# A change to a kernel

A Trainium2 kernel in raw Bass. Each change is traced through the code before it is run; then its result is given, and at the end why.

## The inputs

From the reference program:

~~~python
D_MODEL = 1024
BATCH = 1
SEQ = 256
DEPTH = 2
N_MIXERS = 2
HEAD_DIM = 64
N_HEADS = D_MODEL // HEAD_DIM
N_RWKV = (DEPTH + 1) // 2
N_MOBA = DEPTH // 2
DECAY_LORA = max(32, int(round(1.8 * D_MODEL ** 0.5 / 32)) * 32)
AAA_LORA = max(32, int(round(1.8 * D_MODEL ** 0.5 / 32)) * 32)
GATE_LORA = max(32, int(round(0.6 * D_MODEL ** 0.8 / 32)) * 32)
GN_EPS = HEAD_DIM * 1e-5
MOBA_BLOCK = 256
MOBA_TOPK = 3
Q_CHUNK = 128
ROPE_THETA = 10000.0
D_FF = -(-8 * D_MODEL // (3 * 256)) * 256
ALPHA = (2 * DEPTH) ** 0.25
BETA = (8 * DEPTH) ** -0.25
LN_EPS = 1e-5
DEPTH_2 = 1
N_MEM = 256
CONV_CH = D_MODEL
CONV_WIDTH = 31
N_HEADS_2 = 8
HEAD_DIM_2 = D_MODEL // N_HEADS_2
ATTN_W = N_HEADS_2 * HEAD_DIM_2
IDX_HEADS = 8
IDX_DIM = 64
TOPK_MAX = 256
Q_BLOCK = 128
X_HEADS = 4
X_HEAD_DIM = 128
X_W = X_HEADS * X_HEAD_DIM
D_FF_2 = 4 * D_MODEL
EPS = 1e-6
IN_SIZES = (CONV_CH, CONV_CH, ATTN_W, ATTN_W, ATTN_W, IDX_HEADS * IDX_DIM, IDX_DIM, IDX_HEADS, D_MODEL, D_MODEL)
def setup_inputs(seed=0):
    out = dict(first_inputs(seed))
    for name, value in second_inputs(seed + 1).items():
        if name != "x":
            out[name + "_2"] = value
    return out
def setup_inputs(seed=0):
    import zlib
    import numpy as np
    out = dict(_drawn_inputs(seed))
    spreads = {}
    factors = {'rwkv_w1': 5.401,
     'rwkv_w2': 5.311,
     'rwkv_a0': 4.056,
     'rwkv_k_k': 5.147,
     'rwkv_k_a': 3.688,
     'rwkv_gn_g': 3.933,
     'rwkv_gn_b': 6.626,
     'norm_mix_g_2': 3.373,
     'b_gate_2': 8.0,
     'conv_b_2': 3.853,
     'conv_ln_g_2': 7.099,
     'conv_ln_b_2': 7.965,
     'norm_x_g_2': 8.0,
     'norm_mem_g_2': 8.0,
     'norm_ffn_g_2': 9.617,
     'norm_final_g_2': 8.093}
    for name, (base, spread) in spreads.items():
        noise = np.random.default_rng([zlib.crc32(name.encode()), seed]).standard_normal(out[name].shape)
        drawn = base * np.exp(spread * noise) if base else spread * noise
        out[name] = __import__('jax').numpy.asarray(drawn.astype(out[name].dtype))
    for name, factor in factors.items():
        out[name] = (out[name] * factor).astype(out[name].dtype)
    return out
~~~

## The kernel

This version passes the check below. Parts that the changes do not touch are left out, as marked.

~~~python
from contextlib import ExitStack
import numpy as np
import concourse.bass as bass
from concourse import mybir
F32 = mybir.dt.float32
F32R = mybir.dt.float32r
ALU = mybir.AluOpType
ACT = mybir.ActivationFunctionType
AX = mybir.AxisListType.X
C = 1024
T = 256
KT = 8
FF = 2816
FF2 = 4096
ALPHA = 4 ** 0.25
CDEC = float(np.exp(-0.5))
GN_EPS = 64e-5
LN_EPS = 1e-5
EPS = 1e-6
NEG = -1e30
TAKEN = -3e38
VECS = ['mu0', 'mu1', 'mu2', 'mu3', 'mu4', 'mu5', 'w0h', 'a0h', 'k_k', 'k_a', 'r_k',
        'mixg0', 'mixb0', 'ffng0', 'ffnb0', 'mixg1', 'mixb1', 'ffng1', 'ffnb1',
        'conv_b', 'cln_g', 'cln_b', 'nmix', 'nx', 'nmem', 'nffn', 'bgc', 'bga'] + [f'cw{i}' for i in range(31)]
# ... lines 25 to 31 stand in the diff
def constants():
    a = np.zeros((128, NCST), np.float32)
    p = np.arange(128)[:, None]
    f = np.arange(128)[None, :]
    def put(name, v):
        o, w = CST[name]
        a[:, o:o + w] = v
    put('ident', p == f)
    p64, f64 = p % 64, np.arange(64)[None, :]
    put('atm', np.concatenate([p64 < f64, p64 <= f64, p64 < f64, p64 <= f64], 1))
    put('eye64', p64 == f64)
    put('lvl', np.concatenate([((p64 >> (l + 1)) == (f64 >> (l + 1))) & ((p64 >> l) & 1 == 1) & ((f64 >> l) & 1 == 0) | (p64 == f64)
                               for l in range(4, 6)], 1))
    put('m16', ((f64 >> 4) == (p64 >> 4)) & (p64 < f64))
    put('blk', (f64 >> 4) == (p64 >> 4))
# ... lines 47 to 56 stand in the diff
    put('c01', ok)
# ... lines 58 to 64 stand in the diff
    return np.concatenate([((k // 16) == (m // 16)) & (k % 16 == r) for r in range(15)], 1).astype(np.float32)
class Own:
    def __init__(self, engine, sem):
        self.engine, self.sem, self.n = engine, sem, 0
    def __call__(self, inst):
        inst.then_inc(self.sem, 1)
        self.n += 1
    def done(self):
        self.engine.wait_ge(self.sem, self.n)
NW = 3
NLOW = 4096 + 2 * NW * 2048
NPA = NLOW + 18048
HVI = VECS.index('w0h') * 8
HVG = VECS.index('bgc') * 8
EARLY = ['lora', 'g1', 'v00', 'v01', 'v10', 'v11', 'k0', 'r0', 'k1', 'r1', 'k2', 'r2', 'k3', 'r3',
         'g2', 'gn', 'sel']
def ffn_names(f, n, units):
    out = []
    for j in range(n + 1):
        if j < n:
            out += [f'f{f}{u}{j}' for u in units]
        if j >= 1:
            out.append(f'f{f}d{j - 1}')
    return out
RING = (EARLY + ['wo0', 'wo1', 'wo2', 'wo3', 'mkA'] + ffn_names(0, 11, 'gu') + ['mkB']
        + ['mv0s', 'mv1s', 'ln1', 'mq0', 'mk0s', 'mq1', 'mk1s', 'mq2', 'mk2s', 'mv2s', 'mv3s', 'mq3', 'mk3s',
           'mo0', 'mo1', 'mo2', 'mo3', 'mvA'] + ffn_names(1, 11, 'gu') + ['mvB', 'ln3']
        + [f'c{u}{j}' for j in range(4) for u in 'ag'] + ['qi0', 'qi1', 'kiwi']
        + [f'q{j}' for j in range(4)] + [f'kk{j}' for j in range(4)] + ['va0', 'va1', 'vb0', 'vb1']
        + [f'gc{j}' for j in range(4)] + [f'ga{j}' for j in range(4)]
        + [f'ao{j}' for j in range(4)] + [f'co{j}' for j in range(4)] + [f'mx{j}' for j in range(4)]
        + ['xq0', 'xq1', 'xo0', 'xo1'] + ffn_names(2, 16, 'u') + ['nfin'])
MEMW = ['mkA', 'mkB', 'mvA', 'mvB']
RAW = EARLY + MEMW + ['ln1', 'ln3', 'kiwi', 'nfin']
SPLIT = [n for n in RING if n not in RAW]
W = {n: i for i, n in enumerate(SPLIT)}
PARTS = {'g2': 2, 'gn': 2, 'ln1': 2, 'ln3': 2, 'kiwi': 2}
# ... lines 102 to 110 left out
H_AT = {'y': 0, 'ln0': 4, 'ln1': 8, 'mo': 12, 'ln2': 16, 'nmix': 20, 'ao': 24, 'co': 28, 'mx': 32, 'nx': 36, 'xo': 52, 'nffn': 54}
CHAN = ['y', 'ln0', 'ln1', 'ln2', 'nmix', 'nx', 'nffn']
GAINS = {'y': (None, None), 'ln0': ('mixg0', 'mixb0'), 'ln1': ('ffng0', 'ffnb0'),
# ... lines 114 to 116 left out
def build(nc, a, out):
    ctx = ExitStack()
    with ctx:
# ... lines 120 to 123 left out
        with nc.sbuf_tensor("SL", [128, 2048], F32R) as SL, nc.sbuf_tensor("XH", [128, 2048], F32R) as XH:
            pass
        Sb = ctx.enter_context(nc.sbuf_tensor("Sb", [128, 2048], F32))
        Xb = ctx.enter_context(nc.sbuf_tensor("Xb", [128, 2048], F32))
        KX = ctx.enter_context(nc.sbuf_tensor("KX", [128, 4, 256], F32))
        VX = ctx.enter_context(nc.sbuf_tensor("VX", [128, 2, 512], F32))
        ST = ctx.enter_context(nc.sbuf_tensor("ST", [128, 512], F32))
        HV = ctx.enter_context(nc.sbuf_tensor("HV", [128, 32], F32))
        with nc.sbuf_tensor("PA", [128, NPA], F32) as PA:
# ... lines 133 to 138 left out
        with nc.sbuf_tensor("PF", [128, 2048], F32) as PF, nc.sbuf_tensor("HH", [128, 2, 512], F32R) as HH, \
                nc.sbuf_tensor("HL", [128, 2, 512], F32R) as HL:
            pass
        with nc.sbuf_tensor("PK", [128, 6384], F32), nc.sbuf_tensor("KL", [128, 2048], F32R) as KL:
            pass
        with nc.sbuf_tensor("PM", [128, 16000], F32), nc.sbuf_tensor("ML", [128, 2048], F32R) as ML:
            pass
        with nc.sbuf_tensor("PV", [128, 4608], F32), nc.sbuf_tensor("VS", [128, 4, 2048], F32R) as VS, \
                nc.sbuf_tensor("PN", [128, 1152], F32), nc.sbuf_tensor("VT", [128, 2, 2048], F32R) as VT:
            pass
        PH = ctx.enter_context(nc.sbuf_tensor("PH", [128, NPA - NLOW], F32))
        PS = [ctx.enter_context(nc.psum_tensor(f"PS{i}", [128, 512], F32)) for i in range(8)]
        def sem(n):
            return ctx.enter_context(nc.semaphore(n))
        s_vo, s_ao, s_go = sem("dve_own"), sem("act_own"), sem("pool_own")
        s_gb = sem("mix_gains_in")
        s_vec0, s_x1 = sem("mu_in"), sem("xT1_in")
        s_vec, s_x, s_mem, s_cst, s_p2, s_xres, s_out = (
            sem(n) for n in ("vec_in", "xT_in", "mem_in", "const_in", "w2a2_in", "x_in", "out_done"))
        s_ring = [sem(f"ring{i}_in") for i in range(5)]
        s_hi, s_lo, s_wdone = sem("w_hi"), sem("w_lo"), sem("w_used")
        s_mix, s_lora, s_low, s_vp, s_vv = (sem(n) for n in ("mixed", "lora_mm", "lora_out", "vproj_mm", "v_out"))
        s_vwh, s_vwl, s_xvh, s_xvl = (sem(n) for n in ("v_w_hi", "v_w_lo", "xv_hi", "xv_lo"))
        s_kr, s_dz, s_dt, s_mid, s_ee = (sem(n) for n in ("kr_mm", "decay_mm", "decay_tanh", "decay_mid", "decay_exp"))
        s_kq, s_nm, s_nr, s_rs_, s_gr, s_gk = (sem(n) for n in ("k_sq", "k_norm_mm", "k_norm", "r_out", "r_decayed", "k_decayed"))
        s_ks, s_yp, s_bm, s_bv = (sem(n) for n in ("k_scaled", "rk_out", "bonus_mm", "bonus_out"))
        s_mkv, s_mkvo, s_mt, s_mte = sem("mem_mm"), sem("mem_out"), sem("memT_mm"), sem("memT_out")
        s_at, s_ad, s_fm, s_gt, s_gta, s_gtg = (sem(n) for n in ("form_out", "form_unit", "form_mm", "gate_mm", "gate_out", "gate_pool"))
        s_tu, s_tua, s_iw, s_wt, s_ix, s_xz = (sem(n) for n in ("turn_mm", "turn_out", "inv_w_mm", "inv_w", "inv_xz_mm", "inv_xz"))
        s_rh, s_rr, s_sv, s_sa, s_st, s_ss = (sem(n) for n in ("rhs_mm", "rhs", "solve_mm", "solved", "state_mm", "state"))
        s_ou, s_yy, s_zero, s_ve = sem("y_mm"), sem("y_out"), sem("zeroed"), sem("v_by_head_in")
        s_g1, s_g2, s_g3, s_g4, s_yn = (sem(n) for n in ("gn_centred", "gn_sq", "gn_var", "gn_std", "y_normed"))
        s_sq, s_rv, s_rsd, s_rr_, s_nv, s_na = (sem(n) for n in ("rms_sq", "rms_var", "rms_std", "rms_rstd", "rms_out0", "rms_out1"))
        s_tr, s_tca, s_tcv, s_th, s_tl = (sem(n) for n in ("chan_mm", "chan_act", "chan_dve", "act_hi", "act_lo"))
        s_ho = sem("half_out_mm")
        s_nx, s_nq, s_nb = (sem(n) for n in ("k_sumsq", "k_rnorm_wide", "k_rnorm_mm"))
        s_ef, s_dx, s_dd, s_se, s_sn, s_zb, s_zt, s_xb = (sem(n) for n in (
            "block_form_mm", "block_masked", "blocks", "block_row_mm", "block_row", "block_inv", "block_turn_mm", "block_invT"))
        s_lv, s_ls, s_ln_, s_ly, s_lx, s_lh, s_h3v, s_h3g = (sem(n) for n in (
# ... lines 178 to 184 stand in the diff
        s_q2, s_kim, s_kia, s_im, s_rl, s_sx, s_sel = (sem(n) for n in (
            "qkv_out", "kiwi_mm", "kiwi_out", "index_mm", "index_relu", "index_score", "selected"))
        s_cm, s_cc, s_csq, s_cvm, s_crv, s_crs, s_cn, s_cs = (sem(n) for n in (
            "conv_mean_mm", "conv_centred", "conv_sq", "conv_var_mm", "conv_var", "conv_std", "conv_normed", "conv_silu"))
        s_gm, s_hx, s_qx, s_fin, s_qs = (sem(n) for n in ("mixed_gates", "h_sum", "cross_q", "final", "cross_q_small"))
        def cst(n):
            o, w = CST[n]
            return CB[:, o:o + w]
        def vec(n, k):
            i = VECS.index(n) * 8 + k
            return VB[:, i:i + 1]
        ident = cst('ident')
        def ring(name):
            return RG[:, SLOT[name], :]
        def landed(name):
            return s_ring[SLOT[name]], LANDED[name]
        FREED = {'lora': (s_lora, 2), 'g1': (s_lora, 4), 'v00': (s_vwl, 1), 'v01': (s_vwl, 2), 'v10': (s_vwl, 3), 'v11': (s_vwl, 4),
                 'mkA': (s_mkv, 2), 'mkB': (s_mkv, 4), 'mvA': (s_mkv, 6), 'mvB': (s_mkv, 8), 'g2': (s_gt, 4), 'gn': (s_gtg, 2), 'sel': (s_se, 10),
                 'ln1': (s_lh, 2), 'ln3': (s_sq, 8), 'kiwi': (s_kim, 1)}
        for j in range(4):
            FREED[f'k{j}'], FREED[f'r{j}'] = (s_kr, 2 * j + 1), (s_kr, 2 * j + 2)
        for n_, w_ in W.items():
            FREED[n_] = (s_lo, w_ + 1)
        H = Hb[:, :].rearrange("p (t c) -> p t c", t=2)
        S1 = Sb[:, :].rearrange("p (t c) -> p t c", t=2)
        XT = Xb[:, :].rearrange("p (k t) -> p k t", k=8)
        def area(base, o):
            def take(n):
                nonlocal o
                r = base[:, o:o + n]
                o += n
                return r
# ... lines 217 to 243 left out
        NS = [[Xb[:, 0:432], Xb[:, 432:864], Xb[:, 864:1232], Xb[:, 1232:1664], Hb[:, 0:496]],
# ... lines 245 to 266 left out
        GT_ = PA[:, 12288:14336].rearrange("p (h s w) -> p h s w", h=2, s=4)
        SQ = AR[:, 0, :, :, :].rearrange("p c s t -> p (c s t)")
        Xi = Hb[:, :].rearrange("p (h g n) -> p h g n", h=2, g=4)
        XZ = Sb[:, :].rearrange("p (g a n) -> p g a n", g=4, a=2)
        Xq, Zq = XZ[:, :, 0, :], XZ[:, :, 1, :]
        Wq = Xb[:, 1024:2048].rearrange("p (g n) -> p g n", g=4)
        BV1, GT1 = (w[:, 0:4, :].rearrange("p a t -> p (a t)").rearrange("p (h s w) -> p h s w", h=2, s=2) for w in (BE, KA))
        i4 = cst('eye64').unsqueeze(1).broadcast_to([128, 4, 64])
        atm = cst('atm').unsqueeze(1).broadcast_to([128, 2, 256])
        m16 = cst('m16').unsqueeze(1).broadcast_to([128, 8, 64])
        blk = cst('blk').rearrange("p (b r) -> p b r", b=4).unsqueeze(1).broadcast_to([128, 4, 4, 16])
        eye16 = cst('eye16').unsqueeze(1).broadcast_to([128, 16, 16])
        def row_at(r):
            b = [r in rows for rows in ROWS].index(True)
            o = sum(16 * (16 - q) for q in ROWS[b] if q > r)
            return b, o, o + 16 * (16 - r)
        def lvl(l):
            off = CST['lvl'][0] + 64 * (l - 4)
            return CB[:, off:off + 64].unsqueeze(1).broadcast_to([128, 4, 64])
        E2 = (slice(0, 64), slice(64, 128))
        TY = ((6, 3), (2, 3))
        def sub(s):
            return s // 2, slice(64 * s, 64 * s + 64), slice(64 * (s % 2), 64 * (s % 2) + 64)
        def col(n):
            return slice(64 * n, 64 * n + 64)
        GTf = v3(PF[:, 0:1024], 512)
        HTf = v3(PF[:, 1024:2048], 512)
        GB = PH[:, 4096:6144]
        take = area(PH, 0)
        QQ = take(2048).rearrange("p (k t) -> p k t", k=8)
        KK = take(2048).rearrange("p (k t) -> p k t", k=8)
        V2 = take(2048).rearrange("p (t c) -> p t c", t=2)
# ... lines 299 to 304 stand in the diff
        sinb = cst('sin').unsqueeze(1).broadcast_to([128, 2, 256])
        take = area(PH, 0)
        UB = take(8 * 286).rearrange("p (k t) -> p k t", k=8)
        CV = take(2048).rearrange("p (k t) -> p k t", k=8)
        Q3 = take(2048).rearrange("p (k t) -> p k t", k=8)
        K3 = take(2048).rearrange("p (k t) -> p k t", k=8)
        V3 = take(2048).rearrange("p (t c) -> p t c", t=2)
        GC = take(2048).rearrange("p (k t) -> p k t", k=8)
        GA = take(2048).rearrange("p (k t) -> p k t", k=8)
        TM3 = take(3072)
        WI = take(16)
        SC = take(384)
        sgb = [TM3[:, i * 512:(i + 1) * 512] for i in range(2)]
        QI = TM3[:, 1024:2048].rearrange("p (k t) -> p k t", k=4)
        KI = TM3[:, 2048:2304]
        RL = [TM3[:, 2304:2688], TM3[:, 2688:3072]]
        CVf = CV.rearrange("p k t -> p (k t)")
        cmean, crst, SQC = K3[:, 0, :], K3[:, 1, :], Q3.rearrange("p k t -> p (k t)")
        AO, MX, MO = (XH, SL), (XH, KL), (XH, ML)
        sp = [(0, 128), (128, 384)]
        def hp(h):
            return slice(64 * (h % 2), 64 * (h % 2) + 64)
        class Att:
            def __init__(self, at, nh, q, k, v, outp, od, scale, causal, tmp, banks, mask):
                self.at, self.nh, self.q, self.k, self.v, self.outp, self.od = at, nh, q, k, v, outp, od
                self.scale, self.causal, self.banks, self.mask = scale, causal, banks, mask
                self.W = 384 if causal else 512
                self.Sm = v3(tmp[:, 0:768], 384) if causal else None
                o = 768 if causal else 0
                self.P = v3(tmp[:, o:o + 3 * self.W], self.W)
                self.PT = v3(tmp[:, 2048:2048 + 2 * self.W], self.W)
                self.sp = [(0, 128), (128, 384)] if causal else [(0, 256), (256, 512)]
                self.blocks = [(0, 0), (128, 128), (256, 256)] if causal else [(0, 0), (128, 256), (256, 128), (384, 384)]
                self.st = ST[:, 64:88].rearrange("p (s n) -> p s n", n=8)
        A1 = Att(0, 16, lambda h: QQ[hp(h), h // 2, :], lambda h: KK[hp(h), h // 2, :], lambda h, s: V2[:, s, h * 64:h * 64 + 64],
                 lambda h: (hp(h), OT[:, h // 2, :], h % 2 == 1), 2, 0.125, True, TMP, (0, 1, 2, 2, 3, 3), cst('cmask'))
# ... lines 341 to 354 left out
        def sync_program(d):
# ... lines 356 to 378 left out
            for h in range(2):
                d.dma_start(Xb[:, 1024 * h:1024 * h + 1024], a['xT'][:, 1024 * h:1024 * h + 1024]).then_inc((s_x, s_x1)[h], 16)
# ... lines 381 to 392 left out
            d.dma_start(CB[:, :], a['cst']).then_inc(s_cst, 16)
# ... lines 394 to 421 left out
            gains('ln1', a['lnfg'][0:1, :], a['lnfb'][0:1, :])
# ... lines 423 to 485 left out
        def tensor_program(e):
            def split_ready(name):
                e.wait_ge(s_lo, W[name] + 1)
            def chan_piece(name, b, m, ready=None, two=None):
                for k in range(8):
                    if ready is not None and k % 2 == 0:
                        e.wait_ge(s_tl, ready + k // 2 + 1)
# ... lines 493 to 499 left out
            def chan_two(name, b0, b1, ready):
                split_ready(name)
                for k in range(8):
                    if k % 2 == 0:
                        e.wait_ge(s_tl, ready + k // 2 + 1)
# ... lines 505 to 513 left out
            def wide_piece(name, banks, ready=None):
# ... lines 515 to 521 left out
                else:
                    for kp in range(4):
                        e.wait_ge(s_tl, ready + kp + 1)
# ... lines 525 to 531 left out
            def wide_half(name, banks, tt, ready):
                if tt == 0:
                    split_ready(name)
                for k in range(8):
                    e.wait_ge(s_tl, ready + 8 * tt + k + 1)
# ... lines 537 to 551 left out
            def token_piece(name, b, tt, kp, nk=8, ready=None, two=None, ks=range(4)):
                for k in ks:
                    kk_ = 4 * kp + k
                    if ready is not None and kk_ % 2 == 0:
                        e.wait_ge(s_tl, ready + kk_ // 2 + 1)
# ... lines 557 to 561 left out
                elif kp == nk // 4 - 1:
# ... lines 563 to 578 left out
            def memory_turn(kps):
# ... lines 580 to 582 left out
                for kp in kps:
                    if kp >= 2:
                        e.wait_ge(s_mte, kp - 1)
                    for m in range(2):
                        for tt in range(2):
                            k = 2 * kp + m
                            o_ = PS[2 + kp % 2][:, (2 * m + tt) * 128:(2 * m + tt + 1) * 128]
                            t = e.transpose(o_, MEM[:, tt, k * 128:(k + 1) * 128], ident)
                    t.then_inc(s_mt, 1)
            def to_chan(name, src, banks, between=None):
                for tt in range(2):
                    if tt and between is not None:
                        mem_unit(between)
                    if name in ('ln0', 'ln1', 'ln2'):
# ... lines 597 to 603 left out
                    for k in range(8):
                        o_ = PS[banks[k // 2]][:, (2 * (k % 2) + tt) * 128:(2 * (k % 2) + tt + 1) * 128]
                        t = e.transpose(o_, src[:, tt, k * 128:(k + 1) * 128], ident)
                        if tt and k % 2:
                            t.then_inc(s_tr, 1)
            def ffn(f, gated, ready, mem_units=8):
                n, at = FFN_N[f], FFN_AT[f]
                for j in range(n + 1):
                    if j < n:
                        for u, un in enumerate('gu' if gated else 'u'):
                            if gated and j:
                                e.wait_ge(s_fa, SUMS_AT[f] + 2 * j - 1 + u)
                            elif j >= 2:
# ... lines 617 to 622 left out
                            wide_piece(f'f{f}{un}{j}', (2 * u, 2 * u + 1) if gated else (2 * (j % 2), 2 * (j % 2) + 1),
                                       H_AT[ready] if (j, u) == (0, 0) else None)
# ... lines 625 to 630 left out
            def down(f, n, j, tt, mem_units):
# ... lines 632 to 636 left out
                for h in range(2):
# ... lines 638 to 644 left out
                    elif j == n - 1:
# ... lines 646 to 683 left out
            def attention_pairs(i):
# ... lines 685 to 714 left out
                if i in (12, 14):
                    e.wait_ge(s_rp, 8)
# ... lines 717 to 762 left out
            def bonus(j):
# ... lines 764 to 766 left out
                for m in range(2):
                    for q in range(4):
                        o_ = 8 * m + 2 * q
                        for pp in E2:
                            t = e.matmul(PS[7][pp, o_:o_ + 2], rS2[j % 2][pp, m * 256 + q * 64:m * 256 + q * 64 + 64], cst('ones')[pp, 0:2],
                                         start=True, stop=True)
                t.then_inc(s_bm, 1)
            def form(half, u, b):
                q = u // 2
                c, ts, tc = sub(q)
                for n in range(2):
                    m = 4 * half + 2 * (u % 2) + n
                    for k, src in enumerate((BE, KA)):
                        o_ = 256 * n + 128 * k
                        for pp in E2:
                            t = e.matmul(PS[b][pp, o_:o_ + 128].rearrange("p (a t) -> p a t", a=2), src[pp, m, ts], AR[pp, m, c, :, tc],
                                         start=True, stop=True)
                t.then_inc(s_fm, 1)
            def norm_sums(j):
# ... lines 786 to 788 left out
                for q in range(4):
                    t = e.matmul(PS[6][:, 2 * q:2 * q + 2], qq[:, q * 128:q * 128 + 128], cst('sel2'), start=True, stop=True)
# ... lines 791 to 826 left out
            for j in range(4):
                for n, (name, i, slot) in enumerate(((f'k{j}', 4, 0), (f'r{j}', 5, 1))):
# ... lines 829 to 831 left out
                    for m in range(2):
# ... lines 833 to 837 left out
                        elif m and j:
# ... lines 839 to 847 left out
                    elif n == 0:
# ... lines 849 to 856 left out
            def turned(half, banks):
                for q in range(3):
                    for i, src in enumerate((BE, KA)):
                        b, o_ = (banks[i], 256 * q) if q < 2 else (banks[2], 256 * i)
                        for n in range(4):
                            for pp in E2:
                                t = e.matmul(PS[b][pp, o_ + 64 * n:o_ + 64 * n + 64], src[pp, 4 * half + n, 64 * q:64 * q + 64], ident[pp, pp],
# ... lines 864 to 881 left out
            def invert_xz(half, l, g):
# ... lines 883 to 885 left out
                if l == 4:
# ... lines 887 to 889 left out
                    elif half == 0:
# ... lines 891 to 983 left out
            def turn_y(part):
                for c in range(2):
                    e.wait_ge(s_yn, 2 * part + c + 1)
                    for j in range(2):
                        for q in (2 * c, 2 * c + 1):
                            o_ = PS[TY[part][j]][:, :].rearrange("p (e q t) -> p e q t", e=2, q=4)[:, :, q, :]
                            t = e.transpose(o_, YE[:, part, q, 128 * j:128 * j + 128], ident)
                        if c:
                            t.then_inc(s_tr, 1)
            def invert(half):
                for l in (4, 5):
# ... lines 995 to 998 left out
                    elif l == 4:
# ... lines 1000 to 1066 left out
            out_a(1, 1)
            rhs_v(1, 2)
            e.wait_ge(s_mte, 4)
            turn_y(0)
            rhs_s(1, 2)
            state_k(1, 2)
            solve(1, 2)
            out_vs(1, 2)
            state_b(1, 2)
            out_a(1, 2)
            rhs_v(1, 3)
            rhs_s(1, 3)
            solve(1, 3)
            out_vs(1, 3)
            out_a(1, 3)
            e.wait_ge(s_yy, 7)
            split_ready('wo0')
            token_piece('wo0', 4, 0, 0, ready=H_AT['y'])
            token_piece('wo0', 6, 1, 0)
            split_ready('wo1')
            e.wait_ge(s_yy, 8)
            token_piece('wo1', 5, 0, 0)
            turn_y(1)
            token_piece('wo1', 7, 1, 0)
            split_ready('wo2')
            token_piece('wo2', 4, 0, 1, ready=H_AT['y'])
            split_ready('wo3')
            token_piece('wo3', 5, 0, 1)
            token_piece('wo2', 6, 1, 1)
            token_piece('wo3', 7, 1, 1)
            to_chan('ln0', S1, [0, 1, 2, 3], 0)
            mem_unit(1)
# ... lines 1099 to 1107 stand in the diff
                    e.wait_ge(s_rp, heads // 2 + 2)
                attention_pairs(heads)
                heads += 1
            heads = 0
            token(('mv0s', 'mv1s'), (0, 1), ready=H_AT['ln1'])
            e.wait_ge(s_mkvo, 4)
            for j in range(4):
                if j == 3:
                    split_ready('mv2s')
                    step()
                    token_piece('mv2s', 6, 0, 0)
                    step()
# ... lines 1120 to 1126 stand in the diff
                    stepping = u in (3, 4, 5, 6, 7)
                    if u == 3:
                        e.wait_ge(s_v2, 2)
                    if u == 4:
                        e.wait_ge(s_rp, 1)
                    if u == 6:
                        e.wait_ge(s_v2, 3)
# ... lines 1134 to 1150 stand in the diff
                    kx = 4 * kp + k
                    if tt == 0 and h == 0 and k % 2 == 0:
                        e.wait_ge(s_tl, H_AT['mo'] + kx // 2 + 1)
                    t = mm3(e, PS[4 + 2 * tt + h][:, :], act_kt(kx, tt, MO), wsl(f'mo{n}', 512, k, 0, 512), kx == 0, kx == 7)
                if ks[-1] < 3:
                    return
                if tt:
                    t.then_inc(s_wdone, 1)
                elif kp:
                    t.then_inc(s_ho, 1)
# ... lines 1161 to 1167 stand in the diff
            step()
            split_ready('mo1')
            moba_out(1, 0)
            step()
            moba_out(1, 1)
            step()
            for n in range(2, 4):
                split_ready(f'mo{n}')
                for tt in range(2):
                    moba_out(n, tt, (0, 1))
                    if (n, tt) != (3, 1):
                        step()
            for tt in range(2):
                for n in range(2, 4):
                    moba_out(n, tt, (2, 3))
            to_chan('ln2', S1, [0, 1, 2, 3], 4)
            mem_unit(5)
            ffn(1, True, 'ln2', 6)
            e.wait_ge(s_ly, 7)
            mem_unit(6)
            mem_unit(7)
            to_chan('nmix', S1, [0, 1, 2, 3])
            for j in range(4):
                if j >= 2:
                    e.wait_ge(s_ub, j - 1)
                if j:
                    chan(f'ca{j}', 2 * (j % 2))
                else:
                    chan_two('ca0', 0, 6, H_AT['nmix'])
                chan(f'cg{j}', 2 * (j % 2) + 1)
            e.wait_ge(s_ub, 3)
            e.wait_ge(s_mkvo, 8)
# ... lines 1200 to 1257 left out
            def conv_mean():
                for k in range(8):
                    if k % 2 == 0:
                        e.wait_ge(s_tap, 30 * (k + 2))
                    t = e.matmul(PS[4][:, 0:256], cst('ones'), CV[:, k, :], start=k == 0, stop=k == 7)
                t.then_inc(s_cm, 1)
            def conv_var():
                for k in range(8):
                    if k % 4 == 0:
                        e.wait_ge(s_csq, k // 4 + 1)
                    t = e.matmul(PS[5][:, 0:256], cst('ones'), SQC[:, k * 256:k * 256 + 256], start=k == 0, stop=k == 7)
                t.then_inc(s_cvm, 1)
            e.wait_ge(s_q2, 20)
            for j in range(4):
# ... lines 1272 to 1279 left out
                chan_piece(f'ao{j}', j % 2, 0, H_AT['ao'] if j == 0 else None, AO)
                chan_piece(f'ao{j}', j % 2, 1, None, AO)
            for j in range(4):
                if j >= 2:
                    e.wait_ge(s_gm, j + 3)
                chan(f'co{j}', 2 + j % 2, H_AT['co'] if j == 0 else None)
            token(('mx0', 'mx1'), (4, 6), ready=H_AT['mx'], two=MX)
# ... lines 1287 to 1295 left out
            wide_half('xq0', (4, 5), 0, H_AT['nx'])
            turn_half('nx', 1)
            wide_half('xq0', (4, 5), 1, H_AT['nx'])
# ... lines 1299 to 1335 left out
            for tt in range(2):
                for n in range(2):
# ... lines 1338 to 1346 left out
                    token_piece(f'xo{n}', XO[2 * tt + n], tt, 0, 4, H_AT['xo'] if (tt, n) == (0, 0) else None)
            wide_half('f2u0', (0, 1), 0, H_AT['nffn'])
            e.wait_ge(s_hx, 6)
            turn_half('nffn', 1)
            wide_half('f2u0', (0, 1), 1, H_AT['nffn'])
            e.wait_ge(s_hx, 8)
            ffn(2, False, None)
        def scalar_program(s):
# ... lines 1355 to 1371 left out
            def y_hi(part, i):
# ... lines 1373 to 1375 left out
                s.activation(AH[:, sl], Xb[:, sl], ACT.Copy, bias=0.0, scale=1.0).then_inc(s_th, 1)
# ... lines 1377 to 1380 left out
            def chan_out(name, dst, banks):
                n = CHAN.index(name)
                g_, b_ = GAINS[name]
                for kp in range(5):
# ... lines 1385 to 1394 left out
                    if kp:
# ... lines 1396 to 1398 left out
                        s.activation(AH[:, sl], Xb[:, sl], ACT.Copy, bias=0.0, scale=1.0).then_inc(s_th, 1)
            def half_hi(name, tt, ks):
                n = CHAN.index(name)
                for k in ks:
                    if k < 2:
                        s.wait_ge(s_tr, 4 * n + 2 * tt + k + 1)
                    else:
                        s.wait_ge(s_tl, H_AT[name] + 8 * tt + k - 1)
# ... lines 1407 to 1426 left out
            def sqrt_table():
                s.activation(ST[:, 4:5], cst('ones')[:, 0:1], ACT.Sqrt, bias=0.0, scale=1.0)
            def square(tt, h):
                sl = slice(h * 512, h * 512 + 512)
                o_ = ST[:, 2 * tt + h:2 * tt + h + 1]
                s.activation(S1[:, tt, sl], H[:, tt, sl], ACT.Square, bias=0.0, scale=1.0, accum_out=o_).then_inc(s_sq, 1)
# ... lines 1433 to 1694 left out
                    y_even(0)
                solved(1, q)
                if q == 2:
                    y_hi(0, 0)
                if q == 3:
                    y_hi(0, 1)
                if q < 3:
                    state_out(1, q)
                outputs(1, q)
                if q < 2:
                    memory_turned((2 + q,))
                if q == 2:
                    gn_square(3, 0, 1)
            gn_sqrt(3, 0, 1)
            ahead('wo0', 1)
            gn_square(4, 1, 1)
            s.wait_ge(s_yn, 3)
            ahead('wo0', 2)
            gn_sqrt(4, 1, 1)
            y_out(1)
            ahead('wo1')
            ahead('mkA', 1)
            layer_norm(0)
            chan_out('ln0', XT, [0, 1, 2, 3])
            mem_out(1)
            ffn(0, True)
            ahead('mkB', 1)
            layer_norm(1)
            chan_out('ln1', XT, [0, 1, 2, 3])
            mem_out(3)
            def rope_raw(u, name):
                piece_done(name)
# ... lines 1727 to 1732 stand in the diff
                    s.activation(V2[:, tt, h * 512:h * 512 + 512], PS[banks[tt]][:, :], ACT.Copy, bias=0.0, scale=1.0).then_inc(s_v2, 1)
            ahead('mv0s')
            ahead('mv1s')
            moba_v(0, (0, 1), 'mv1s', 3)
            heads = 0
            for j in range(4):
                if j == 3:
                    ahead('mv2s')
                    attention(A1, heads)
                    attention(A1, heads + 1)
                    heads += 2
                    ahead('mv3s')
                    moba_v(1, (6, 7), 'mv3s', 4)
                for u, name in ((2 * j, f'mq{j}'), (2 * j + 1, f'mk{j}s')):
                    ahead(name)
                    if u >= 3:
                        attention(A1, heads)
                        if u == 7:
                            for c in range(2):
                                s.wait_ge(s_oa, 2 * c + 2)
                                rounded(OTf, (c,), 1.0, XH)
                            rope_raw(u, name)
                        attention(A1, heads + 1)
                        heads += 2
                    if u < 7:
                        rope_raw(u, name)
            ahead('mo0')
            for n in range(2):
                attention(A1, heads + n)
# ... lines 1762 to 1767 stand in the diff
            for n in range(4, 7):
                attention(A1, heads + n)
            s.wait_ge(s_oa, 8)
            rounded(OTf, (3,), 1.0, XH)
            ahead('mo2')
            ahead('mvA', 1)
            layer_norm(2)
            chan_out('ln2', XT, [0, 1, 2, 3])
            mem_out(5)
            ffn(1, True)
            ahead('ln3', 1)
            layer_norm(3)
            for tt in range(2):
                for h in range(2):
                    s.wait_ge(s_h3v if tt else s_h3g, h + 1)
                    square(tt, h)
                    if (tt, h) == (1, 0):
                        rms_std(1, 0)
            rms_std(1, 1)
            mem_out(6)
            mem_out(7)
            chan_out('nmix', XT, [0, 1, 2, 3])
            def first_taps(j):
                s.wait_ge(s_ub, j + 1)
                for k in (2 * j, 2 * j + 1):
                    t = s.activation(CV[:, k, :], UB[:, k, 30:286], ACT.Identity, bias=vec('conv_b', k), scale=vec('cw30', k))
                t.then_inc(s_tap0, 1)
            for j in range(4):
                ahead(f'ca{j}')
                if j:
                    first_taps(j - 1)
                ahead(f'cg{j}')
# ... lines 1800 to 1860 left out
            s.wait_ge(s_tl, H_AT['ao'] + 4)
# ... lines 1862 to 1940 left out
        def vector_program(v):
# ... lines 1942 to 1956 left out
            def y_low(part):
                for c in (2 * part, 2 * part + 1):
                    sl = slice(c * 512, c * 512 + 512)
                    v.wait_ge(s_th, H_AT['y'] + c + 1)
                    v.tensor_tensor(AL[:, sl], Xb[:, sl], AH[:, sl].bitcast(F32), ALU.subtract).then_inc(s_tl, 1)
            def chan_out(name, dst, banks):
                n = CHAN.index(name)
                g_, b_ = GAINS[name]
                for kp in range(5):
                    if kp in (1, 3):
                        v.wait_ge(s_tr, 4 * n + kp + 1)
                        for m in range(2):
# ... lines 1969 to 1972 left out
                            elif b_:
# ... lines 1974 to 1977 left out
                    if kp:
                        c = kp - 1
                        sl = slice(c * 512, c * 512 + 512)
                        v.wait_ge(s_th, H_AT[name] + c + 1)
                        v.tensor_tensor(AL[:, sl], Xb[:, sl], AH[:, sl].bitcast(F32), ALU.subtract).then_inc(s_tl, 1)
            def remainder(name, src, chunks, scale=1.0, two=(AH, AL)):
                for c in chunks:
                    sl = slice(c * 512, c * 512 + 512)
                    v.wait_ge(s_th, H_AT[name] + c + 1)
                    v.scalar_tensor_tensor(out=two[1][:, sl], in0=src[:, sl], scalar=scale, in1=two[0][:, sl].bitcast(F32),
                                           op0=ALU.mult, op1=ALU.subtract).then_inc(s_tl, 1)
# ... lines 1989 to 2011 left out
            def half_low(name, tt, ks):
                for k in ks:
                    v.wait_ge(s_th, H_AT[name] + 8 * tt + k + 1)
                    v.scalar_tensor_tensor(out=AL[:, half_k(k, tt)], in0=turned_k(name, k, tt), scalar=vec(GAINS[name][0], k),
                                           in1=AH[:, half_k(k, tt)].bitcast(F32), op0=ALU.mult, op1=ALU.subtract).then_inc(s_tl, 1)
# ... lines 2017 to 2079 left out
            def ffn(f, gated):
                n, at = FFN_N[f], FFN_AT[f]
                for j in range(n + 1):
                    if j < n:
# ... lines 2084 to 2096 left out
                        elif gated:
# ... lines 2098 to 2198 left out
            def decay(j):
# ... lines 2200 to 2207 left out
                for q in range(4):
                    t = v.tensor_tensor_scan(cs[:, q, 1:129], cst('ones'), sg[:, q * 128:q * 128 + 128], 0.0, ALU.mult, ALU.add)
# ... lines 2210 to 2258 left out
            def gate_bonus(c):
# ... lines 2260 to 2265 left out
                gain, shift = (gn[:, o_:o_ + 512].rearrange("p (h w) -> p h w", h=2).unsqueeze(2).broadcast_to([128, 2, 2, 256]) for o_ in (0, 512))
# ... lines 2267 to 2326 left out
            def group_norm(n, c, half, step):
# ... lines 2328 to 2331 left out
                o_ = 128 + 16 * (2 * c + half)
                mu_, va_ = ST[:, o_:o_ + 8], ST[:, o_ + 8:o_ + 16]
# ... lines 2334 to 2379 left out
            for step in (3, 5, 6, 7):
                group_norm(1, 0, 0, step)
            for step in (0, 1):
                group_norm(2, 1, 0, step)
            for g in range(4):
                inverse_w(1, 5, g)
            for step in (3, 5, 6, 7):
                group_norm(2, 1, 0, step)
            ahead('wo0', 0)
            y_odd(0)
            for step in (0, 1):
                group_norm(3, 0, 1, step)
            y_low(0)
            for step in (3, 5, 6, 7):
                group_norm(3, 0, 1, step)
            for step in (0, 1):
                group_norm(4, 1, 1, step)
            ahead('wo0', 1)
            for step in (3, 5, 6, 7):
                group_norm(4, 1, 1, step)
            ahead('wo0', 2)
            y_odd(1)
            y_low(1)
            ahead('wo1')
            ln_token(0, 1, 'wo2', 'wo3')
            chan_out('ln0', XT, [0, 1, 2, 3])
            ffn(0, True)
            v.wait_ge(s_lh, 1)
            ffn_parts(1, 0, 0)
            ahead('mkB', 1)
            ffn_parts(1, 0, 1)
            ln_second(1)
# ... lines 2412 to 2419 stand in the diff
            def moba_remainder(chunks):
                for c in chunks:
                    sl = slice(c * 512, c * 512 + 512)
                    v.wait_ge(s_th, H_AT['mo'] + c + 1)
                    v.tensor_tensor(ML[:, sl], OTf[:, sl], XH[:, sl].bitcast(F32), ALU.subtract).then_inc(s_tl, 1)
            ahead('mv0s')
            ahead('mv1s')
            heads = 0
            for j in range(4):
                if j == 3:
                    ahead('mv2s')
                    attention(A1, heads)
                    attention(A1, heads + 1)
                    heads += 2
                    ahead('mv3s')
                    rope_turned(5)
                for u, name in ((2 * j, f'mq{j}'), (2 * j + 1, f'mk{j}s')):
                    ahead(name)
                    if u == 7:
                        attention(A1, heads, lambda: rope_turned(6))
                        attention(A1, heads + 1, lambda: (moba_remainder((0, 1)), rope_turned(7)))
                        heads += 2
                    elif u >= 3:
                        attention(A1, heads)
                        attention(A1, heads + 1, (lambda: rope_turned(u - 1)) if u != 6 else None)
                        heads += 2
                    elif u:
                        rope_turned(u - 1)
            ahead('mo0')
            for n in range(4):
                attention(A1, heads + n, (lambda: moba_remainder((2,))) if n == 2 else None)
            ahead('mo1')
# ... lines 2452 to 2472 left out
            def taps(count):
                nonlocal taps_n
                for n in range(taps_n, min(taps_n + count, 240)):
# ... lines 2476 to 2480 left out
                    elif n % 60 >= 2:
# ... lines 2482 to 2485 left out
            def picks(count):
                nonlocal picks_n
                for n in range(picks_n, min(picks_n + count, 35)):
# ... lines 2489 to 2491 left out
                    if n >= 32:
                        t = (v.tensor_scalar(SC, SC, TAKEN, None, ALU.is_equal) if n == 32 else
                             v.tensor_tensor(SC, SC, cst('c01'), ALU.mult) if n == 33 else
                             v.tensor_scalar(SC, SC, -1.0, -NEG, ALU.add, ALU.mult))
                    elif n % 2 == 0:
# ... lines 2497 to 2535 left out
            own_dve(v.tensor_tensor(SC, SC, cst('cmask'), ALU.add))
# ... lines 2537 to 2550 left out
            def gate_a(j):
                piece_done(f'ao{j}')
                d_ = GA[:, 2 * j:2 * j + 2, :].rearrange("p m t -> p (m t)")
                v.scalar_tensor_tensor(out=d_, in0=d_, scalar=1.0, in1=PS[j % 2][:, :], op0=ALU.add, op1=ALU.mult).then_inc(s_gm, 1)
# ... lines 2555 to 2578 left out
            for j in range(4):
# ... lines 2580 to 2583 left out
                d_ = GC[:, 2 * j:2 * j + 2, :].rearrange("p m t -> p (m t)")
                own_dve(v.scalar_tensor_tensor(out=d_, in0=d_, scalar=1.0, in1=PS[2 + j % 2][:, :], op0=ALU.add, op1=ALU.mult))
                own_dve.done()
                d2 = GA[:, 2 * j:2 * j + 2, :].rearrange("p m t -> p (m t)")
                v.tensor_tensor(d2, d2, d_, ALU.add).then_inc(s_gm, 1)
# ... lines 2589 to 2636 left out
        def gpsimd_program(g):
# ... lines 2638 to 2649 left out
            def h_out(q):
                gains = ring('ln1') if q == 1 else GB
                if q == 1:
                    g.wait_ge(*landed('ln1'))
# ... lines 2654 to 2667 left out
            for u in range(8):
                g.wait_ge(s_rw, u + 1)
                if u >= 2:
                    g.wait_ge(s_rp, u - 1)
                g.tensor_tensor(rc[u % 2].rearrange("p (m t) -> p m t", m=2), raw[u % 2].rearrange("p (m t) -> p m t", m=2),
                                cosb, ALU.mult).then_inc(s_rc, 1)
# ... lines 2674 to 2699 left out
def vectors(i):
# ... lines 2701 to 2712 left out
    return np.ascontiguousarray(np.concatenate([g[n].reshape(8, 128).T for n in VECS], 1))
# ... lines 2714 to 2717 left out
def kernel(**inputs):
# ... lines 2719 to 2723 left out
    arrays = {
        'cst': constants(), 'sel': selectors(), 'vec': vectors(i), 'xT': rows(i['x'][0].T), 'x': i['x'][0], 'mem': i['mem_2'][0],
# ... lines 2726 to 2744 left out
~~~

## The check

Each version is built for the chip and then run in the instruction-level simulator with its race detector on. The run must end, and the outputs must be finite and agree with the reference within bounds. A version can fail by a data race, a semaphore race, a deadlock, NaN or inf, wrong values, a read of memory that it has not written, or a refusal by the build. The simulator fills memory that was never written with NaN and refuses most reads of bytes that still belong to an earlier tile.

## Change 1, to the kernel above

~~~diff
--- before.py
+++ after.py
@@ -25,7 +25,7 @@
 CST = {}
 _at = 0
 for _n, _w in [('ident', 128), ('atm', 256), ('lvl', 128), ('m16', 64), ('eye64', 64), ('blk', 64), ('eye16', 16), ('ones', 128),
-               ('sel2', 2), ('pad', 14), ('perm', 128), ('cmask', 384), ('c01', 384), ('cos', 256), ('sin', 256)]:
+               ('sel2', 2), ('pad', 14), ('cmask', 384), ('c01', 384), ('cos', 256), ('sin', 256)]:
     CST[_n] = (_at, _w)
     _at += _w
 NCST = _at
@@ -47,10 +47,6 @@
     put('eye16', (p % 16) == np.arange(16)[None, :])
     put('ones', 1.0)
     put('sel2', (p // 64) == np.arange(2)[None, :])
-    n_out, n_in = f % 64, p % 64
-    same = (p // 64) == (f // 64)
-    put('perm', np.where(same & (n_out < 32) & (n_in == n_out + 32), -1.0, 0.0)
-        + np.where(same & (n_out >= 32) & (n_in == n_out - 32), 1.0, 0.0))
     t1 = np.arange(256)[None, :] - 128
     ok = np.concatenate([f <= p, t1 <= p], 1)
     put('cmask', np.where(ok, 0.0, NEG))
@@ -58,7 +54,7 @@
     inv = (np.float32(10000.0) ** (-np.arange(0, 64, 2, dtype=np.float32) / np.float32(64))).astype(np.float32)
     ang = np.arange(T, dtype=np.float32)[None, :] * inv[:, None]
     put('cos', np.tile(np.cos(ang), (4, 1)))
-    put('sin', np.tile(np.sin(ang), (4, 1)))
+    put('sin', np.where(p64 < 32, -1.0, 1.0) * np.tile(np.sin(ang), (4, 1)))
     return a
 def selectors():
     k, m = np.arange(128)[:, None], np.arange(128)[None, :]
@@ -178,7 +174,8 @@
             "ln_var", "ln_std", "ln_rstd", "ln_out", "ln_out1", "ln_h", "ln_h3_dve", "ln_h3_pool"))
         s_fc, s_fa = sem("ffn_small"), sem("ffn_summed")
         s_fg, s_fx, s_fhh, s_fhl, s_dn = (sem(n) for n in ("ffn_gate", "ffn_prod", "ffn_hi", "ffn_lo", "ffn_down_mm"))
-        s_rw, s_rc, s_pm, s_rp, s_v2 = (sem(n) for n in ("rope_raw", "rope_cos", "rope_mm", "rope_out", "moba_v"))
+        s_rw, s_rc, s_rp, s_v2 = (sem(n) for n in ("rope_raw", "rope_cos", "rope_out", "moba_v"))
+        s_rot = [sem(f"rope_rotated{n}_in") for n in range(2)]
         s_sc, s_mx, s_ex, s_pn, s_pt, s_pta, s_pv, s_oa = (sem(n) for n in (
             "score_mm", "score_max", "exped", "probs", "probsT_mm", "probsT", "pv_mm", "head_out"))
         s_sg, s_ub, s_tap, s_pad, s_tap0 = (sem(n) for n in ("conv_sig", "conv_in", "conv_taps", "conv_pad", "conv_first"))
@@ -299,6 +296,7 @@
         OT = take(2048).rearrange("p (k t) -> p k t", k=8)
         raw = [take(512) for _ in range(2)]
         rc = [take(512) for _ in range(2)]
+        rot = [Xb[:, 1024 + 512 * n:1536 + 512 * n] for n in range(2)]
         TMP = take(3072)
         OTf = OT.rearrange("p k t -> p (k t)")
         cosb = cst('cos').unsqueeze(1).broadcast_to([128, 2, 256])
@@ -1099,9 +1097,6 @@
             ffn(0, True, 'ln0', 2)
             to_chan('ln1', S1, [0, 1, 2, 3], 2)
             mem_unit(3)
-            def rope_turn(u):
-                e.wait_ge(s_rw, u + 1)
-                e.matmul(PS[4 + u % 4][:, :], cst('perm'), raw[u % 2], start=True, stop=True).then_inc(s_pm, 1)
             def step():
                 nonlocal heads
                 if heads < 12 and heads % 4 == 0:
@@ -1120,7 +1115,6 @@
                     token_piece('mv2s', 7, 1, 0)
                     split_ready('mv3s')
                     token_piece('mv3s', 6, 0, 1)
-                    rope_turn(5)
                     token_piece('mv3s', 7, 1, 1)
                 for u, name in ((2 * j, f'mq{j}'), (2 * j + 1, f'mk{j}s')):
                     split_ready(name)
@@ -1134,17 +1128,13 @@
                     if u == 7:
                         e.wait_ge(s_v2, 4)
                     if u >= 4:
-                        e.wait_ge(s_rp, u - 3)
+                        e.wait_ge(s_rw, u - 3)
                     chan_piece(name, 4 + u % 4, 0)
                     if stepping:
                         step()
-                        if u != 6:
-                            rope_turn(u - 1)
                     chan_piece(name, 4 + u % 4, 1)
                     if stepping:
                         step()
-                    elif u:
-                        rope_turn(u - 1)
             def moba_out(n, tt, ks=range(4)):
                 kp, h = n // 2, n % 2
                 for k in ks:
@@ -1161,7 +1151,7 @@
             split_ready('mo0')
             e.wait_ge(s_rp, 5)
             moba_out(0, 0, (0, 1))
-            rope_turn(7)
+            e.wait_ge(s_rw, 8)
             moba_out(0, 0, (2, 3))
             step()
             moba_out(0, 1)
@@ -1727,6 +1717,11 @@
                 if u >= 2:
                     s.wait_ge(s_rp, u - 1)
                 s.activation(raw[u % 2], PS[4 + u % 4][:, :], ACT.Copy, bias=0.0, scale=1.0).then_inc(s_rw, 1)
+                if u == 0:
+                    s.wait_ge(s_tl, H_AT['ln1'] + 4)
+                s.wait_ge(s_rw, u + 1)
+                for o_, i_ in ((0, 32), (32, 0), (64, 96), (96, 64)):
+                    s.dma_start(rot[u % 2][o_:o_ + 32, :], raw[u % 2][i_:i_ + 32, :]).then_inc(s_rot[u % 2], 16)
             def moba_v(h, banks, name, half_mm):
                 for tt in range(2):
                     s.wait_ge(s_ho, half_mm) if tt == 0 else piece_done(name)
@@ -1762,6 +1757,7 @@
             ahead('mo1')
             turned_heads(A1, heads + 2)
             s.wait_ge(s_oa, 6)
+            s.wait_ge(s_rp, 8)
             rounded(OTf, (2,), 1.0, XH)
             exped(A1, heads + 2)
             attention(A1, heads + 3)
@@ -2412,8 +2408,8 @@
             chan_out('ln1', XT, [0, 1, 2, 3])
             def rope_turned(u):
                 d_ = (QQ, KK)[u % 2][:, 2 * (u // 2):2 * (u // 2) + 2, :]
-                v.wait_ge(s_pm, u + 1)
-                own_dve(v.tensor_tensor(d_, PS[4 + u % 4][:, :].rearrange("p (m t) -> p m t", m=2), sinb, ALU.mult))
+                v.wait_ge(s_rot[u % 2], 64 * (u // 2) + 64)
+                own_dve(v.tensor_tensor(d_, rot[u % 2].rearrange("p (m t) -> p m t", m=2), sinb, ALU.mult))
                 own_dve.done()
                 v.wait_ge(s_rc, u + 1)
                 v.tensor_tensor(d_, d_, rc[u % 2].rearrange("p (m t) -> p m t", m=2), ALU.add).then_inc(s_rp, 1)
~~~

### Trace

1. Hunks in order.
- `CST` loses `perm` (128 columns), so `cmask`, `c01`, `cos` and `sin` move down.
- `constants()` drops the perm matrix.
- `sin` gets a sign by partition.
- `s_pm` goes; `s_rot[0..1]` arrive.
- `rot[n]` is Xb columns 1024:1536 and 1536:2048.
- The tensor program loses `rope_turn`. Its bank wait becomes `s_rw >= u-3`, and `e.wait_ge(s_rw, 8)` replaces `rope_turn(7)`.
- Scalar `rope_raw` gains two waits and four DMAs per u.
- Scalar waits `s_rp >= 8` before `rounded(OTf, (2,), 1.0, XH)`.
- Vector `rope_turned` reads `rot` instead of PSUM.

2. Values. The old matmul with `perm[n_in, n_out]` gave -raw[n+32] for n below 32 and +raw[n-32] for n from 32, in each group of 64. The DMA pairs (0,32), (32,0), (64,96), (96,64) put raw[32:64] at rows 0:32 and raw[0:32] at rows 32:64, and likewise above 64. The new table is -sin where `p64 < 32` and +sin elsewhere. `p64` is [128,1], the tile is [128,256], and `p64` is defined earlier in the function. The product is the same. `n_out`, `n_in` and `same` have no other printed use. The only printed reader of `sin` is `sinb`, and of `perm` the removed matmul; left-out lines are not judged.

3. Who owns Xb? `SL` and `XH` are opened, closed, and followed by `Sb` and `Xb` of the same sizes, so XH evidently lies on Xb. `rot[0]` is then XH chunk 2 and `rot[1]` chunk 3. Before the rope, `chan_out('ln1')` uses Xb: ACT copies it to AH and DVE subtracts into AL. Could the first DMA overwrite an unread chunk? At u = 0 scalar waits `s_tl >= H_AT['ln1'] + 4` = 12, the fourth `s_tl` increment of ln1. Each increment follows the DVE read of Xb, and each DVE read waited on `s_th`, which the ACT read of that chunk increments. All readers of the four chunks are finished, and so are the writes they read. The u = 1 DMAs follow the same wait on the same sequencer.

4. XH writes during the rope. At u = 7 `rounded` writes chunks 0 and 1, Xb 0:1024, disjoint from rot. Chunk 2 would hit `rot[0]`, last read by `rope_turned(6)`; `s.wait_ge(s_rp, 8)` now stands before it. Chunk 3 follows later on scalar. Both are ordered after every rope read. Layer norm 2 turns into Xb later still.

5. DMA against its source. ACT writes raw[u%2], increments `s_rw`, then `s.wait_ge(s_rw, u + 1)` holds the issue until that write has completed. Can ACT's write at u+2 overtake the DMA's read? It waits `s_rp >= u+1`, incremented by `rope_turned(u)`, which waited for the DMA and for `s_rc >= u+1`, Pool's read of the same raw. For u = 2 that is `s_rp >= 1`; for u = 7, `s_rp >= 6`. Closed for both readers.

6. DMA against its destination. The DMA for u writes `rot[u%2]` after `s_rp >= u-1`, so `rope_turned(u-2)` has finished. Its second add comes after `own_dve.done()`, so the rot read in the multiply is complete too.

7. Semaphore counts. Each u adds 4·16 = 64 to its parity's semaphore. Waits: u=0 64, u=1 64, u=2 128, u=5 192, u=7 256. The Trainium skill's DMA page warns that two DMAs sharing a semaphore can fill each other's count. Here each wait needs the full total of all four, and the next group of that parity is issued only after `s_rp` passes the previous wait. No later increment can stand in.

8. PSUM banks 4 to 7. Bank 4+u%4 is now written by `chan_piece` and read only by ACT. At u = 4 `s_rw >= 1` covers u = 0; at u = 7 `s_rw >= 4` covers u = 3. For mv2s and mv3s in banks 6 and 7, last readers are raw(2) and raw(3). Does PE know these are over? `step()` at heads = 4, during u = 5, waits `s_rp >= 4`, which implies `s_rw >= 4`. Closed. At u = 6 and 7, the retained `s_v2 >= 3` and `>= 4` protect banks 6 and 7 from the mv reads.

9. Output banks. `moba_out(0,0)` starts in bank 4 after `s_rp >= 5`, so raw(4) is done. Bank 5 needs raw(5), bank 6 raw(6), bank 7 raw(7). The new `s_rw >= 8` precedes `moba_out(0,1)` in bank 6 and both `moba_out(1,·)`. Removing the old DVE reads removes their need for `s_rp`.

10. Lost transitive `s_rp` waits for QQ and KK. The old u = 5, 6, 7 waits were 2, 3, 4. `step()` still waits 2 at head 0, 4 at head 4, 6 at head 8, and `attention_pairs` waits 8 at heads 12 and 14. The Q/K readers keep their guards.

11. Could the new waits cycle? Head 0 needs ropes 0 and 1; scalar issues those DMAs at u = 0, 1 and vector turns them at u = 1, 2. Head 4 needs rope 3, done in the callback of head 3, whose DMA was issued at u = 3. Head 8 needs rope 5: scalar raw(5) waits `s_rp >= 4`, already met, and vector turns 5 before u = 6. At u = 7 scalar issues raw(7) and its DMAs after head 10; raw(7) needs `s_rp >= 6`. Vector turns 6 in head 10's callback and 7 in head 11's. Scalar's `s_rp >= 8` comes after head 11 and depends on nothing scalar has yet to issue. PE's `s_rw >= 8` stands where `rope_turn(7)` already waited for it.

12. Legality and space. ACT may issue plain DMAs; source and destination are SBUF and F32, partition steps only in dim 0, rows of 512 elements. The DVE product has two SBUF inputs both starting at partition 0. CB shrinks by 512 bytes per partition. Semaphores grow by one net.

13. The riskiest new access is the rot buffer sharing bytes with XH chunks 2 and 3. It is closed on entry by `s_tl >= 12` and on exit by `s_rp >= 8`. No fault stands in the printed lines; the forecast is a pass, with left-out uses of `perm` or Xb as the remaining doubt.

Verdict before the run: it passes the check (chance of passing: 88 in 100).

### Result

The version passed the check. It also gave the right result on a Trainium2 chip.

## Why change 1 passed

A near version failed with a semaphore race:

~~~text
SemaphoreRace: DVE (I-947) waits for semaphore $216 rope_rotated_in >= 64, which can be met by Activation (I-3355) (incremented it to 16), Activation (I-3356) (incremented it to 32), Activation (I-3357) (incremented it to 48), Activation (I-3358) (incremented it to 64) and also by Activation (I-3365) (incremented it to 80), Activation (I-3366) (incremented it to 96), Activation (I-3367) (incremented it to 112), Activation (I-3368) (incremented it to 128): on hardware the wait may pass after either.
~~~

From that version to this one:

~~~diff
--- before.py
+++ after.py
@@ -175,5 +175,6 @@
         s_fc, s_fa = sem("ffn_small"), sem("ffn_summed")
         s_fg, s_fx, s_fhh, s_fhl, s_dn = (sem(n) for n in ("ffn_gate", "ffn_prod", "ffn_hi", "ffn_lo", "ffn_down_mm"))
-        s_rw, s_rc, s_rot, s_rp, s_v2 = (sem(n) for n in ("rope_raw", "rope_cos", "rope_rotated_in", "rope_out", "moba_v"))
+        s_rw, s_rc, s_rp, s_v2 = (sem(n) for n in ("rope_raw", "rope_cos", "rope_out", "moba_v"))
+        s_rot = [sem(f"rope_rotated{n}_in") for n in range(2)]
         s_sc, s_mx, s_ex, s_pn, s_pt, s_pta, s_pv, s_oa = (sem(n) for n in (
             "score_mm", "score_max", "exped", "probs", "probsT_mm", "probsT", "pv_mm", "head_out"))
@@ -1721,5 +1722,5 @@
                 s.wait_ge(s_rw, u + 1)
                 for o_, i_ in ((0, 32), (32, 0), (64, 96), (96, 64)):
-                    s.dma_start(rot[u % 2][o_:o_ + 32, :], raw[u % 2][i_:i_ + 32, :]).then_inc(s_rot, 16)
+                    s.dma_start(rot[u % 2][o_:o_ + 32, :], raw[u % 2][i_:i_ + 32, :]).then_inc(s_rot[u % 2], 16)
             def moba_v(h, banks, name, half_mm):
                 for tt in range(2):
@@ -2408,5 +2409,5 @@
             def rope_turned(u):
                 d_ = (QQ, KK)[u % 2][:, 2 * (u // 2):2 * (u // 2) + 2, :]
-                v.wait_ge(s_rot, 64 * u + 64)
+                v.wait_ge(s_rot[u % 2], 64 * (u // 2) + 64)
                 own_dve(v.tensor_tensor(d_, rot[u % 2].rearrange("p (m t) -> p m t", m=2), sinb, ALU.mult))
                 own_dve.done()
~~~

The easiest place to break is the completion count of the rotation DMAs. Each `rope_raw(u)` issues four, adding 4·16 = 64. The ACT guard `s.wait_ge(s_rp, u - 1)` exists only for `u >= 2`, so the DMAs for u = 1 can be in flight beside those for u = 0.

The near version gave all of them one `s_rot`. DVE's wait for 64 could then be met by Activation I-3355 to I-3358 or also by I-3365 to I-3368. By the increments these are likely the groups of u = 0 and u = 1.

Here `s_rot[u % 2]` separates the two. The next group on the same semaphore is u + 2, and ACT waits for `s_rp >= u + 1` before issuing it. `rope_turned(u)` raises `s_rp` to that value only after its own wait on the rotated bytes. Thus `64 * (u // 2) + 64` means 64 for u = 0 and 1, and 256 for u = 7, and can be met only by the complete groups up to u.

The deciding rule is in the Trainium skill's DMA page and in the message: DMAs in flight that share a semaphore can fill each other's count. Reuse of bytes is closed separately: `H_AT['ln1'] + 4` = 12 guards entry into `Xb`, and `s.wait_ge(s_rp, 8)` guards the later `XH` chunks.

The trace in hindsight. The forecast was right. Step 7 decided it: 64 per group, a separate semaphore per parity, and the next same-parity issue held behind `s_rp`. The near version's message confirms that this count was the sensitive point. Steps 3 and 4 correctly guard the shared `Xb` and `XH` bytes, and steps 8 to 10 account for the removed PE waits. Step 3 inferred the `XH` placement from the printed allocation order and sizes. Steps 2 and 13 left open other uses of `perm` or `Xb` in omitted lines; the simulator pass and the right result on the chip show no failure from them in those runs.

To carry over. When matmuls are replaced by DMAs into alternating buffers, check for each completion wait that every increment on its semaphore that it does not count is ordered after that wait, or after the increments that it counts.
